# A change to a kernel

A Trainium2 kernel in raw Bass. Each change is traced through the code before it is run; then its result is given, and at the end why.

## The inputs

From the reference program:

~~~python
D_MODEL = 1024
BATCH = 1
SEQ = 256
DEPTH = 2
GRID_W = 64
CTX_LEN = 256
D_FF = ((8 * D_MODEL // 3 + 255) // 256) * 256
HALF_STEP = 0.5
N_MOD = 9
RMS_EPS = 1e-6
NEG_INF = -1e30
CONV_CH = D_MODEL // 4
CONV_K = 3
POOL_CH = D_MODEL // 4
POOL_WINDOWS = (2, 4, 8, 16)
POOL_GROUP = POOL_CH // 4
NA_HEAD_DIM = 64
NA_CH = D_MODEL // 2
NA_HEADS = NA_CH // NA_HEAD_DIM
NA_KH_MAX = 8
NA_KW = 16
NA_QC = 16
NA_KB = NA_QC + NA_KW - 1
D_MIX = CONV_CH + POOL_CH + NA_CH
OFF_B = CONV_CH
OFF_C = 2 * CONV_CH
OFF_P = 3 * CONV_CH
OFF_Q = 3 * CONV_CH + POOL_CH
OFF_K = OFF_Q + NA_CH
OFF_V = OFF_K + NA_CH
D_IN = OFF_V + NA_CH
HEAD_DIM = 64
SWA_Q_HEADS = 8
SWA_KV_HEADS = 2
SWA_WINDOW = 128
SB_HEADS = 8
SB_Q_BLOCK = 128
MOBA_HEADS = 8
MOBA_BLOCK = 256
MOBA_TOPK = 3
MOBA_Q_CHUNK = 16
BRANCH_WIDTH = 512
N_BRANCHES = 3
D_FF_2 = 2816
CONV_WIDTH = 3
ROPE_THETA = 10000.0
D_IN_2 = sum(IN_SIZES)
_drawn_inputs = setup_inputs
def setup_inputs(seed=0):
    out = dict(first_inputs(seed))
    for name, value in second_inputs(seed + 1).items():
        if name != "x":
            out[name + "_2"] = value
    return out
def setup_inputs(seed=0):
    import zlib
    import numpy as np
    out = dict(_drawn_inputs(seed))
    spreads = {}
    factors = {'b_mod': 2.696,
     'norm_g': 3.592,
     'rpb': 8.0,
     'norm_mix_2': 3.762,
     'sinks_2': 7.261,
     'norm_ffn_2': 2.798,
     'conv_b_2': 5.707,
     'norm_final_2': 2.822}
    for name, (base, spread) in spreads.items():
        noise = np.random.default_rng([zlib.crc32(name.encode()), seed]).standard_normal(out[name].shape)
        drawn = base * np.exp(spread * noise) if base else spread * noise
        out[name] = __import__('jax').numpy.asarray(drawn.astype(out[name].dtype))
    for name, factor in factors.items():
        out[name] = (out[name] * factor).astype(out[name].dtype)
    return out
~~~

## The kernel

This version passes the check below. Parts that the changes do not touch are left out, as marked.

~~~python
import concourse.bass as bass
from concourse import mybir
from contextlib import ExitStack
import numpy as np
F32 = mybir.dt.float32
F32R = mybir.dt.float32r
ALU = mybir.AluOpType
ACT = mybir.ActivationFunctionType
AX = mybir.AxisListType
P = 128
D = 1024
KD = D // P
# ... lines 13 to 76 left out
        self.kind, self.n, self.k, self.width, self.source, self.start = kind, n, k, width, source, start
        self.more = more
        self.quads = more.get("quads", False)
        self.stride = 4
def build_program(nc, x, c, ctx, c_ctx, w_mod, b_mod, norm_g, ffn_w_in, ffn_w_out, w_in, conv_w, pool_w,
                  pool_scale, rpb, w_out, final_g, norm_mix_2, w_in_2, b_gate_2, sinks_2, w_branch_2,
                  w_out_2, norm_ffn_2, w_up_2, conv_w_2, conv_b_2, w_down_2, norm_final_2, consts, out):
    K = 1024
# ... lines 85 to 141 left out
    sq = fixed("sq", [P, 2, 512], F32, region["scr"] + 8 * K)
# ... lines 143 to 150 left out
    ones = small("ones", [P, P])
# ... lines 152 to 195 left out
    def vec(name, index, n=1):
        i = vec_at[name] + index
        return vecs[:, bass.ds(i, n)] if not isinstance(i, int) else vecs[:, i:i + n]
    def table(name):
        a, b = CONST_COLS[name]
        return const[:, a:b]
    ident, rot, tri = table("ident"), table("rot"), table("tri")
    psum = nc.alloc_psum_tensor("psum", [P, 8, 512], F32)
    bank = [psum[:, b, :] for b in range(8)]
    STAT = bank[4]
    STATS = [bank[4], bank[6]]
    MISC, OUT = bank[2], bank[3]
    score2, turn2 = psum[:, 4:6, :], psum[:, 6:8, :]
    BIAS_BANKS = (3, 6, 7)
    def sem(name):
        return nc.alloc_semaphore(name)
    raw_in = [sem(f"raw_in{slot}") for slot in range(SLOTS)]
    s_ident = sem("s_ident")
    s_tables = sem("s_tables")
    s_rows_first = sem("s_rows_first")
    s_rows = sem("s_rows")
    s_tok = sem("s_tok")
    s_bias = sem("s_bias")
    s_small = sem("s_small")
    hi_done = sem("hi_done")
    lo_done = sem("lo_done")
    acc_done = sem("acc_done")
    acc_free = sem("acc_free")
    quad_in = [sem("quad_in0"), sem("quad_in1")]
    quad_first_in = [[sem(f"quad_first_in{q}_{half}") for half in range(2)] for q in range(3)]
    quad_pe = sem("quad_pe")
    quad_rows = sem("quad_rows")
    quad_turned = sem("quad_turned")
    quad_summed = sem("quad_summed")
    mod_ready = sem("mod_ready")
    mod_step = sem("mod_step")
    silu_done = sem("silu_done")
    g_hi_done = sem("g_hi_done")
    g_lo_done = sem("g_lo_done")
    conv1_done = sem("conv1_done")
    g_mul_done = sem("g_mul_done")
# ... lines 237 to 242 stand in the diff
    diag_done = sem("diag_done")
    rstd_spread = sem("rstd_spread")
    xg_hi = sem("xg_hi")
    xg_lo = sem("xg_lo")
    gain_done = sem("gain_done")
    stat_mixed = sem("stat_mixed")
    rs_done = sem("rs_done")
    rs_copied = sem("rs_copied")
    half_done = sem("half_done")
    half_free = sem("half_free")
    n_mul = sem("n_mul")
    n_aff = sem("n_aff")
    h_hi_done = sem("h_hi_done")
    h_lo_done = sem("h_lo_done")
    memset_done = sem("memset_done")
    init_t = sem("init_t")
    init_copy = sem("init_copy")
    bias_done = sem("bias_done")
    bias_pe = sem("bias_pe")
    mix_pe = sem("mix_pe")
    mix_act = sem("mix_act")
    mix_dve = sem("mix_dve")
    vt_t = sem("vt_t")
    misc_read = sem("misc_read")
    sc_done = sem("sc_done")
    mask_done = sem("mask_done")
    max_step = sem("max_step")
    max_done = sem("max_done")
    sink_neg = sem("sink_neg")
    sink_ready = sem("sink_ready")
    exp_done = sem("exp_done")
    inv_step = sem("inv_step")
    p_ready = sem("p_ready")
    pt_done = sem("pt_done")
    pt_copy = sem("pt_copy")
    pv_done = sem("pv_done")
    o_step = sem("o_step")
    o_done = sem("o_done")
    sb_scores = sem("sb_scores")
    sb_remain = sem("sb_remain")
    sb_scaled = sem("sb_scaled")
# ... lines 284 to 297 left out
    final_t = sem("final_t")
    final_copy = sem("final_copy")
    s_store = sem("s_store")
    plan = []
    units = [0]
    hidden = [0]
    quads = [START_QUADS]
    splits = [0]
    GLU_TILES = 2 * DEPTH * FT
    def gemm(kind, n, k, width, source, **more):
        ph = Phase(kind, n, k, width, source, units[0], **more)
        ph.g0 = hidden[0]
        ph.gm0 = hidden[0] - GLU_TILES
        ph.h0 = splits[0] - KD
        if kind == "branch":
            ph.merge0 = 8 * ph.more["layer"]
            ph.h0 = splits[0]
            splits[0] += KD
        if kind in ("glu", "conv_glu"):
            hidden[0] += n // 2
        if ph.quads:
            ph.quad0 = quads[0]
            quads[0] += n // 4
        units[0] += n
        if plan and plan[-1][0] == "norm" and plan[-1][1]["kind"] in ("plain", "double"):
            ph.more["raw_first"] = nm = plan[-1][1]
            nm["next"] = ph
        if plan and plan[-1][0] == "norm" and plan[-1][1].get("halves"):
            ph.more["halved"] = nm = plan[-1][1]
            nm["next"] = ph
        moving = more.get("moving", "h")
        follows_norm = bool(plan) and plan[-1][0] == "norm"
        if moving == "merged" or kind == "store" and follows_norm:
            ph.joint = 3
        elif moving == "g" or kind in ("glu", "conv_glu") and follows_norm:
            ph.joint = 2
        else:
            ph.joint = 0
        plan.append(("gemm", ph))
        return ph
    n_norm = [0]
# ... lines 339 to 344 stand in the diff
    def norm(kind, **more):
        nm = dict(kind=kind, r=n_norm[0], h0=splits[0], a0=affines[0], f0=shifts[0], x0=raws[0], rs0=rs_count[0],
                  sq0=sets["sq"], add0=sets["add"], set0=sets["set"], root0=sets["root"], half0=sets["half"], **more)
# ... lines 348 to 354 stand in the diff
            sets["half"] += 4
            before = [ph for what, ph in plan if what == "gemm"][-1]
            before.more["halves"] = nm
            nm["before"] = before
            nm["tile"] = T_half[1 if before.more["moving"] == "y" else 0]
            splits[0] += KD
            affines[0] += KD
        if kind != "final":
            splits[0] += KD
            affines[0] += KD
            if kind == "mod":
                shifts[0] += 0 if halves else KD
            else:
                raws[0] += KD
                rs_count[0] += 4 * (more["gain"][0] == "norm_ffn")
                before = [ph for what, ph in plan if what == "gemm"][-1]
                before.more["raw_split"] = nm
        plan.append(("norm_stats", nm))
        if more.get("ahead"):
            plan.append(("quads", None))
            plan.append(("mod_read", (0, "scale")))
        plan.append(("norm", nm))
        n_norm[0] += 1
    def kpc(w2d):
        return w2d.rearrange("(k p) c -> p k c", p=P)
    def pair_source(w, third):
        view = kpc(w)
        def source(i, v):
            return view[:, :, bass.ds(v // 2 * DFF + third * 1024 + i * 256 + v % 2 * P, P)]
        return source
    def tile_source(w, tiles):
        view = kpc(w)
        def source(i, v):
            f = tiles[4 * i + v]
            return view[:, :, f * P:f * P + P]
        return source
    def plain_source(w, col0=0, k0=0, k=KD):
        view = kpc(w)
        def source(i, v):
            return view[:, k0:k0 + k, bass.ds(col0 + i * 512 + v * P, P)]
        return source
    def ffn(width, w1, w2, seg, stats, conv_layer=None, quads_at=(), then_read={}):
        for third, tiles in enumerate(THIRDS):
            gemm("glu" if conv_layer is None else "conv_glu", 2 * tiles, KD, width,
                 pair_source(w1, third), pair=True, layer=conv_layer, third=third, quads=("glu", third) in quads_at)
            for read in then_read.get(third, ()):
                plan.append(("mod_read", read))
            gemm("residual", KD, tiles, width, plain_source(w2, 0, third * 8, tiles), seg=seg,
                 stats=stats and third == 2, moving="g", norm_next=n_norm[0], hidden_end=hidden[0],
                 quads=("residual", third) in quads_at)
    for layer in range(DEPTH):
        last = layer == DEPTH - 1
        if not last:
            plan.append(("tokens", None))
# ... lines 409 to 412 left out
        else:
            norm("mod", width=512, seg=layer * 3, halves=True)
            ffn(512, ffn_w_in[layer, 0], ffn_w_out[layer, 0], layer * 3, True, quads_at=(("glu", 0), ("glu", 1)),
                then_read={1: ((4, "scale"), (4, "gate"), (5, "scale"), (5, "gate"))})
        if not last:
            plan.append(("tables", None))
        norm("mod", width=512, seg=layer * 3 + 1, halves=True)
        if last:
            gemm("store", 4, KD, S, plain_source(w_in[layer], 1024), moving="h", dst="U", f0=8, scale_first=True)
            gemm("store", 4, KD, 512, plain_source(w_in[layer], 1536), moving="h", dst="U", f0=12)
        else:
            gemm("store", 8, KD, 512, plain_source(w_in[layer], 1024), moving="h", dst="U", f0=8, scale_first=True)
        width = S if last else 512
        tiles = (16, 17, 18, 19, 6, 7, 0, 1, 4, 5, 2, 3)
        fill = gemm("fill", 12, KD, width, tile_source(w_in[layer], tiles), moving="h", dst="U", tiles=tiles,
                    widths=(512,) * 4 + (width,) * 8)
        mixed = dict(layer=layer, streams=1 if last else 2, fill=fill)
        plan.append(("mixers", mixed))
        attend = dict(block=1, layer=layer, streams=1 if last else 2, fill=fill, mixed=mixed)
        plan.append(("attend", attend))
        attend["after"] = gemm("residual", KD, KD, width, plain_source(w_out[layer]), seg=layer * 3 + 1, stats=True,
                               moving="y", norm_next=n_norm[0], attend=attend)
        norm("mod", width=width, seg=layer * 3 + 2, halves=not last)
# ... lines 436 to 438 left out
    for layer in range(DEPTH):
        norm("double" if layer == 0 else "plain", gain=("norm_mix", layer * KD))
        gemm("store", SWA_TILES, KD, S, plain_source(w_in_2[layer]), moving="h", dst="U2", f0=0)
        fill = gemm("fill", N_QKV - SWA_TILES + N_GATE, KD, S, plain_source(w_in_2[layer], SWA_TILES * P), moving="h", dst="U2",
                    tiles=tuple(range(SWA_TILES, N_QKV + N_GATE)), widths=(S,) * (N_QKV - SWA_TILES + N_GATE), layer=layer)
        plan.append(("attend", dict(block=2, layer=layer, streams=1, fill=fill)))
# ... lines 445 to 447 left out
        gemm("branch", 12, 4, S, branch_source, layer=layer)
        gemm("residual", KD, KD, S, plain_source(w_out_2[layer]), seg=None, stats=True, moving="merged",
             norm_next=n_norm[0])
        norm("plain", gain=("norm_ffn", layer * KD))
        ffn(S, w_up_2[layer], w_down_2[layer], None, True, conv_layer=layer)
    norm("final", gain=("norm_final", 0))
# ... lines 454 to 559 left out
    for kind, ph in plan:
# ... lines 561 to 571 left out
        for what, arg in ph["items"]:
# ... lines 573 to 611 left out
    for kind, ph in plan:
        if kind == "gemm" and ph.kind == "branch":
# ... lines 614 to 633 left out
        ph = at_["fill"]
# ... lines 635 to 639 left out
        what, hp = j["what"], j["pair"]
# ... lines 641 to 646 left out
    def quad_weights(q0, i, half):
        if isinstance(i, int):
# ... lines 649 to 653 left out
    def gain_of(nm, k):
        if nm["kind"] == "double":
            return gain2[:, k:k + 1]
        return vec(nm["gain"][0], nm["gain"][1] + k)
    def spread_of(nm):
        return STAT[:, S:2 * S] if nm["kind"] == "double" else STAT[:, 0:S]
    def stat_width(nm):
        return 512 if nm["kind"] == "double" else nm.get("width", S)
# ... lines 662 to 675 left out
    def at_least(eng, semaphore, value):
        if isinstance(value, int) and value <= 0:
# ... lines 678 to 683 left out
        if ph.kind in ("glu",) or (m == "h" and ph.more.get("dst") == "U"):
# ... lines 685 to 691 left out
    def _(sp):
# ... lines 693 to 717 left out
        for kind, ph in plan:
# ... lines 719 to 722 left out
            if kind != "gemm":
                continue
            def body(i, first, last, n_units=ph.stride):
                for u in range(n_units):
                    load(ph, i, u)
                    if u == 2 and ph.start == 0 and first:
                        for half in range(2):
                            sp.dma_start(quad_ring[half][:, :, :], quad_weights(3, 0, half)).then_inc(quad_in[half], 16)
                if ph.quads:
                    load_quad(ph.quad0, i)
            steps, left = phase_steps(ph)
            if ph.kind in ("branch", "fill"):
                for i in range(steps):
                    body(i, i == 0, i == steps - 1)
            else:
                repeat(sp, steps, body)
            if left:
                body(steps, False, True, left)
        sp.wait_ge(final_copy, 4)
        sp.dma_start(out.rearrange("b (t p) d -> p (b t) d", p=P), tokens_out[:, :, :]).then_inc(s_store, 16)
        sp.wait_ge(s_store, 16)
    @blk.scalar
    def _(act):
        def split_ahead(ph, u, i):
            t = ph.start + u + AHEAD + ph.stride * i
            slot = (ph.start + u + AHEAD) % SLOTS
            if isinstance(t, int) and t >= total:
                return
            act.wait_ge(raw_in[slot], 16 * ((ph.start + u + AHEAD) // SLOTS + 1) + 16 // SLOTS * ph.stride * i)
            at_least(act, acc_done, t - 3)
            act.activation(w_hi[:, slot, :], raw[:, slot, :], ACT.Copy).then_inc(hi_done, 1)
        act.wait_ge(init_copy, 1)
        act.wait_ge(memset_done, 3)
        for s, name in enumerate(("c", "c_ctx")):
            ins = act.activation(c_pad[:, :, s], vec(name, 0, KD), ACT.Silu)
        ins.then_inc(c_ready, 1)
        def act_tokens():
            act.activation(warm[:, 0:1], eps[:, 0:1], ACT.Sqrt)
            for f in range(KD):
                act.wait_ge(init_copy, f + n_row_tiles + 1)
                square(0, f, X[:, f, :])
        def act_quads():
            for t in range(AHEAD):
# ... lines 766 to 772 stand in the diff
            else:
                act.wait_ge(sq_added, k + norms[r]["add0"] - 2)
            ins = act.activation(sq[:, k % 2, 0:src.shape[-1]], src, ACT.Square)
            if gain is not None:
                ins = act.activation(sq[:, k % 2, S:2 * S], src, ACT.Square, scale=gain)
            ins.then_inc(sq_done, 1)
        def square_half(nm, s, k):
            before = nm["before"]
            if s == 0:
                act.wait_ge(half_free, nm["half0"] + k - 3)
            else:
                act.wait_ge(acc_free, before.start + k + 1)
            act.wait_ge(sq_added, nm["add0"] + (k - 2 if k < 6 or s == 0 else k + 1))
            act.activation(sq[:, k % 2, s * S:s * S + S], X[:, k, s * S:s * S + S], ACT.Square).then_inc(sq_done, 1)
        def root_half(nm, s):
            act.wait_ge(stat_done, nm["set0"] + s + 1)
            act.activation(rstd_tok[:, 2 * s:2 * s + 2], STATS[s][:, 0:2], ACT.Sqrt, scale=1.0 / D, bias=eps[:, 0:1]) \
               .then_inc(rms_done, 1)
        def high_half(nm, s, k):
            seg = nm["seg"]
            act.wait_ge(n_mul, nm["a0"] + KD * s + k + 1)
            act.activation(H_hi[:, k, s * S:s * S + S], nm["tile"][:, k, :], ACT.Identity,
                           bias=modv[:, seg, 0, k, s:s + 1]).then_inc(h_hi_done, 1)
        def residual_halves(ph):
            nm = ph.more["halves"]
            split_ahead(ph, 0, 1)
            act.wait_ge(acc_free, ph.start + 4)
            square(nm["r"], 3, X[:, 3, 0:ph.width])
            for k in range(4, KD):
                square_half(nm, 0, k)
            root_half(nm, 0)
            split_ahead(ph, 1, 1)
            square_half(nm, 1, 4)
            split_ahead(ph, 2, 1)
            square_half(nm, 1, 5)
            high_half(nm, 0, 0)
            high_half(nm, 0, 1)
            split_ahead(ph, 3, 1)
            square_half(nm, 1, 6)
            high_half(nm, 0, 2)
            high_half(nm, 0, 3)
# ... lines 814 to 819 left out
        def act_gemm(ph):
            k = ph.kind
            squares = k == "residual" and ph.more["stats"]
            def square_after(f):
# ... lines 824 to 826 left out
                square(ph.more["norm_next"], f, src, vec("final_g", f) if nm and nm["kind"] == "double" else None)
                if nm:
                    if nm["kind"] == "double":
# ... lines 830 to 888 left out
            elif "halves" in ph.more:
# ... lines 890 to 895 left out
            if squares and "halves" not in ph.more:
# ... lines 897 to 906 left out
        def act_norm_stats(nm):
            r, width = nm["r"], nm.get("width", S)
            if nm.get("halves"):
# ... lines 910 to 913 left out
            act.wait_ge(stat_done, nm["set0"] + 1)
            if nm["kind"] == "double":
                act.wait_ge(stat_mixed, 1)
            ins = act.activation(rstd_tok[:, 0:width // P], STAT[:, 0:width // P], ACT.Sqrt, scale=1.0 / D, bias=eps[:, 0:1])
            if nm["kind"] == "double":
                ins = act.activation(rstd_tok[:, 2:4], rstd_tok[:, 2:4], ACT.Sqrt, scale=1.0 / D, bias=eps2[:, 0:1])
            ins.then_inc(rms_done, 1)
        def act_norm(nm):
            r, width = nm["r"], nm.get("width", S)
            if nm.get("halves"):
# ... lines 924 to 934 left out
            elif nm["kind"] in ("plain", "double"):
# ... lines 936 to 1000 left out
        def act_sb_log(z):
            j = z["pair"]
            act.wait_ge(sb_log, z["log0"] + 8 + j)
            act.activation(sb_e[j][:, :, :], sb_e[j][:, :, :], ACT.Ln, bias=ones[:, 0:1]).then_inc(sb_log, 1)
# ... lines 1005 to 1032 left out
        for kind, ph in plan:
# ... lines 1034 to 1037 left out
            elif kind == "gemm" and ph.kind != "fill":
# ... lines 1039 to 1046 left out
    def _(dve):
        def split_ahead(ph, u, i):
            t = ph.start + u + AHEAD + ph.stride * i
            slot = (ph.start + u + AHEAD) % SLOTS
            if isinstance(t, int) and t >= total:
# ... lines 1052 to 1073 left out
        def quad_sums(q):
# ... lines 1075 to 1078 left out
            dve.tensor_reduce(dst, src, AX.X, ALU.add).then_inc(quad_summed, 1)
# ... lines 1080 to 1089 left out
        def dve_mod(seg, part):
# ... lines 1091 to 1095 left out
            for s in range(2):
                ins = dve.tensor_tensor(dst[:, :, s], dst[:, :, s], vec("b_mod", layer * 72 + i * 24 + a0 * KD, n), ALU.add)
# ... lines 1098 to 1101 left out
            if part == "scale":
                for s in range(2):
                    ins = dve.scalar_tensor_tensor(modv[:, seg, 1, :, s], modv[:, seg, 1, :, s], 1.0,
                                                   vec("norm_g", layer * 24 + i * 8, KD), ALU.add, ALU.mult)
# ... lines 1106 to 1115 left out
        def raw_low(ph, f):
            nm = ph.more["raw_split"]
            src = X[:, f, 0:S] if nm["kind"] == "double" else X2[:, f, :]
            dve.wait_ge(xg_hi, nm["x0"] + f + 1)
            if nm["kind"] == "double":
# ... lines 1121 to 1123 left out
        def evict_half(ph, nm, s, u):
# ... lines 1125 to 1130 left out
            dve.scalar_tensor_tensor(X[:, f, cols], o[:, cols], modv[:, ph.more["seg"], 2, f, s:s + 1], X[:, f, cols],
                                     ALU.mult, ALU.add).then_inc(half_free if s == 0 else acc_free, 1)
        def diag_half(nm, s):
            cols = slice(2 * s, 2 * s + 2)
            dve.wait_ge(rms_done, nm["set0"] + s + 1)
            dve.reciprocal(rstd_tok[:, cols], rstd_tok[:, cols]).then_inc(rstd_done, 1)
            dve.wait_ge(rstd_done, nm["root0"] + s + 1)
            for tb in (2 * s, 2 * s + 1):
                ins = dve.tensor_scalar(rstd_diag[:, tb, :], ident, rstd_tok[:, tb:tb + 1], None, ALU.mult)
            ins.then_inc(diag_done, 1)
        def scale_half(nm, s, k):
            seg = nm["seg"]
            if k == 0:
                dve.wait_ge(rstd_spread, nm["set0"] + s + 1)
# ... lines 1145 to 1149 left out
        def low_half(nm, s, k):
            cols = slice(s * S, s * S + S)
            dve.wait_ge(h_hi_done, nm["h0"] + KD * s + k + 1)
            dve.scalar_tensor_tensor(H_lo[:, k, cols], nm["tile"][:, k, :], modv[:, nm["seg"], 0, k, s:s + 1],
                                     H_hi[:, k, cols].bitcast(F32), ALU.add, ALU.subtract).then_inc(h_lo_done, 1)
        def residual_halves(ph):
            nm = ph.more["halves"]
# ... lines 1157 to 1180 left out
        def dve_gemm(ph):
# ... lines 1182 to 1191 left out
            def step(i, first, last, n_units=ph.stride):
# ... lines 1193 to 1196 left out
                for u in range(n_units):
# ... lines 1198 to 1210 left out
                    elif k == "conv_glu":
# ... lines 1212 to 1218 left out
                        dve.scalar_tensor_tensor(dst[:, 1:S], bank[b][:, 0:S - 1],
                                                 vec("conv_w_2", (layer * 3 + 1) * 2 * FT + f), dst[:, 1:S],
                                                 ALU.mult, ALU.add).then_inc(conv1_done, 1)
                        dve.wait_ge(conv1_done, m + 1)
                        dve.scalar_tensor_tensor(dst[:, 2:S], bank[b][:, 0:S - 2],
                                                 vec("conv_w_2", layer * 3 * 2 * FT + f), dst[:, 2:S],
                                                 ALU.mult, ALU.add).then_inc(acc_free, 1)
# ... lines 1226 to 1230 left out
                    elif k == "residual":
                        f = 4 * i + u
                        dve.wait_ge(acc_done, t + 1)
                        if ph.more["seg"] is None:
                            dve.tensor_tensor(X2[:, f, :], bank[b][:, 0:S], X2[:, f, :], ALU.add).then_inc(acc_free, 1)
                        else:
                            for s in range(width // S):
                                cols = slice(s * S, s * S + S)
                                ins = dve.scalar_tensor_tensor(X[:, f, cols], bank[b][:, cols],
                                                               modv[:, ph.more["seg"], 2, f, s:s + 1], X[:, f, cols],
                                                               ALU.mult, ALU.add)
# ... lines 1242 to 1254 left out
                    elif k == "branch":
# ... lines 1256 to 1262 left out
                        else:
                            dve.tensor_tensor(tmp, bank[b][:, :], g, ALU.mult).then_inc(acc_free, 1)
                            dve.wait_ge(acc_free, t + 1)
                            dve.tensor_tensor(m, m, tmp, ALU.add).then_inc(merge_step, 1)
# ... lines 1267 to 1275 left out
            elif "halves" in ph.more:
# ... lines 1277 to 1284 left out
        def dve_norm_stats(nm):
            r, width = nm["r"], stat_width(nm)
            if nm.get("halves"):
# ... lines 1288 to 1291 left out
            if nm["kind"] == "double":
                dve.wait_ge(stat_done, nm["set0"] + 1)
                dve.tensor_scalar(rstd_tok[:, 2:4], STAT[:, 0:2], EPS, None, ALU.mult).then_inc(rstd_done, 1)
                dve.wait_ge(rstd_done, nm["root0"] + 1)
                dve.tensor_tensor(rstd_tok[:, 2:4], rstd_tok[:, 2:4], STAT[:, 2:4], ALU.add).then_inc(stat_mixed, 1)
            dve.wait_ge(rms_done, nm["set0"] + 1)
            dve.reciprocal(rstd_tok[:, 0:width // P], rstd_tok[:, 0:width // P]).then_inc(rstd_done, 1)
            dve.wait_ge(rstd_done, nm["root0"] + (2 if nm["kind"] == "double" else 1))
            for tb in range(width // P):
                ins = dve.tensor_scalar(rstd_diag[:, tb, :], ident, rstd_tok[:, tb:tb + 1], None, ALU.mult)
            ins.then_inc(diag_done, 1)
        def dve_norm(nm):
            width, kind = nm.get("width", S), nm["kind"]
            if nm.get("halves"):
# ... lines 1306 to 1311 left out
            dve.wait_ge(rstd_spread, nm["set0"] + 1)
            if kind == "mod":
                dve.wait_ge(mod_ready, 2 * nm["seg"] + 1)
                m0 = nm["f0"]
                for k in range(KD + 2):
                    if k < KD:
                        dve.tensor_tensor(T1[:, k, 0:width], X[:, k, 0:width], STAT[:, 0:width], ALU.mult) \
# ... lines 1319 to 1322 left out
            elif kind == "final":
                name, at0 = nm["gain"]
                for k in range(KD):
                    dve.scalar_tensor_tensor(T2[:, k, :], X2[:, k, :], vec(name, at0 + k), STAT[:, 0:S],
                                             ALU.mult, ALU.mult).then_inc(final_mul, 1)
            else:
                dve.tensor_copy(spread_copy[:, :], spread_of(nm)).then_inc(rs_copied, 1)
                for k in range(KD):
                    src = X[:, k, 0:S] if kind == "double" else X2[:, k, :]
                    dve.scalar_tensor_tensor(T2[:, k, :], src, gain_of(nm, k), spread_of(nm), ALU.mult, ALU.mult).then_inc(n_mul, 1)
        def dve_renorm():
            for k in range(KD):
                dve.scalar_tensor_tensor(X2[:, k, :], X[:, k, 0:S], vec("final_g", k), STAT[:, 0:S],
                                         ALU.mult, ALU.mult).then_inc(final_mul, 1)
        def dve_conv_in(mx):
# ... lines 1338 to 1341 left out
            for j in range(2):
# ... lines 1343 to 1345 left out
                dve.scalar_tensor_tensor(y[:, :, 1:S], z[:, :, 0:S - 1], vec("conv_w", layer * 6 + j), y[:, :, 1:S],
                                         ALU.mult, ALU.add).then_inc(mix_dve, 1)
                dve.wait_ge(mix_dve, d0 + 2 * j + 2)
                dve.scalar_tensor_tensor(y[:, :, 0:S - 1], z[:, :, 1:S], vec("conv_w", layer * 6 + 4 + j), y[:, :, 0:S - 1],
                                         ALU.mult, ALU.add).then_inc(mix_dve, 1)
# ... lines 1351 to 1384 left out
        def dve_rope_add(at_, r):
# ... lines 1386 to 1388 left out
            dve.tensor_tensor(U2[:, t0:t0 + w, :], U2[:, t0:t0 + w, :], rope_t[:, 0:w, :], ALU.add).then_inc(rope_dve, 1)
# ... lines 1390 to 1397 left out
        def dve_scores(at_, j):
            n, c0, what, pair = j["n"], j["c0"], j["what"], j["pair"]
            dve.wait_ge(sc_done, n + 1)
            if what == "near":
# ... lines 1402 to 1404 left out
                dve.tensor_tensor(score2[:, :, 0:S], score2[:, :, 0:S],
                                  bias_t[:, 2 * pair:2 * pair + 2, rr:rr + 4, :].rearrange("p h r k -> p h (r k)"),
                                  ALU.add).then_inc(mask_done, 1)
# ... lines 1408 to 1412 left out
            else:
                mask = table("m_band" if what == "swa" else "m_causal").unsqueeze(1).to_broadcast([P, 2, 384])
                dve.scalar_tensor_tensor(score2[:, :, 0:384], score2[:, :, 0:384], SCALE, mask, ALU.mult, ALU.add) \
# ... lines 1416 to 1431 left out
        def dve_weights(j):
# ... lines 1433 to 1435 left out
            if what == "swa":
                dve.tensor_tensor(row_sum[:, c0:c0 + 4], row_sum[:, c0:c0 + 4], sink_e[:, c0:c0 + 4], ALU.add) \
# ... lines 1438 to 1462 left out
        def dve_sb_scores(z):
# ... lines 1464 to 1467 left out
            dve.scalar_tensor_tensor(sb_z[:, z["pair"], :, :], score2[:, :, 0:384], SCALE, mask, ALU.mult, ALU.add) \
               .then_inc(sb_scaled, 1)
        def dve_sb_log(z):
            j = z["pair"]
            dve.wait_ge(sb_log, z["log0"] + 8 + j + 1)
            dve.scalar_tensor_tensor(sb_e[j][:, :, :], sb_z[:, j, :, :], 0.0, sb_e[j][:, :, :], ALU.max, ALU.add) \
# ... lines 1474 to 1516 left out
        for kind, ph in plan:
# ... lines 1518 to 1524 left out
            elif kind == "gemm" and ph.kind != "fill":
                dve_gemm(ph)
                if "raw_first" in ph.more and ph.more["raw_first"]["kind"] == "double":
# ... lines 1528 to 1534 left out
        for q in range(4):
            dve.wait_ge(final_t, q + 1)
            tb, fh = q // 2, q % 2
            dve.tensor_copy(tokens_out[:, tb, fh * 512:fh * 512 + 512], bank[q][:, :]).then_inc(final_copy, 1)
    @blk.gpsimd
    def _(pool):
        pool.memset(ones[:, :], 1.0)
# ... lines 1542 to 1554 left out
                                  ap=[[1, 64], [31, 6], [1, 64]])
                    pool.dma_start(bias_t[64 * b:64 * b + 64, h, :, :], src).then_inc(s_bias, 16)
        pool.wait_ge(memset_done, 3)
        pool_w_load(0)
        bias_load(0)
        def square_sum(r, width):
            nm = norms[r]
            at_least(pool, stat_done, nm["set0"])
            for k in range(1, KD - 1):
                pool.wait_ge(sq_done, nm["sq0"] + k + 1)
                if k > 1:
                    pool.wait_ge(sq_added, nm["add0"] + k - 1)
                pool.tensor_tensor(sq_sum[:, 0:width], sq[:, 0, 0:width] if k == 1 else sq_sum[:, 0:width],
                                   sq[:, k % 2, 0:width], ALU.add).then_inc(sq_added, 1)
        def square_sum_halves(nm):
            at_least(pool, stat_done, nm["set0"])
            for k in range(1, 4):
                pool.wait_ge(sq_done, nm["sq0"] + k + 1)
                if k > 1:
                    pool.wait_ge(sq_added, nm["add0"] + k - 1)
                pool.tensor_tensor(sq_sum[:, :], sq[:, 0, :] if k == 1 else sq_sum[:, :], sq[:, k % 2, :], ALU.add) \
                    .then_inc(sq_added, 1)
            for s in range(2):
                cols = slice(s * S, s * S + S)
                for k in range(4, KD - 1):
                    pool.wait_ge(sq_done, nm["sq0"] + 4 * s + k + 1)
                    pool.wait_ge(sq_added, nm["add0"] + 3 * s + k - 1)
                    pool.tensor_tensor(sq_sum[:, cols], sq_sum[:, cols], sq[:, k % 2, cols], ALU.add).then_inc(sq_added, 1)
        def pool_gemm(ph):
            k, width = ph.kind, ph.width
            if k in ("glu", "conv_glu"):
                hi, lo = (G_hi, G_lo) if k == "glu" else (G2_hi, G2_lo)
                def step(i, first, last):
                    for e in range(2):
                        g = ph.g0 + 2 * i + e
                        pool.wait_ge(g_hi_done, g + 1)
                        pool.tensor_tensor(lo[:, 2 * i + e, 0:width], g32[:, e, 0:width],
                                           hi[:, 2 * i + e, 0:width].bitcast(F32), ALU.subtract).then_inc(g_lo_done, 1)
                repeat(pool, phase_steps(ph)[0], step)
            elif k == "residual" and ph.more["stats"]:
                nm = ph.more.get("raw_split")
# ... lines 1596 to 1601 stand in the diff
                    for e in range(2):
                        f = 2 * u + e
                        pool.wait_ge(h_hi_done, ph.h0 + 2 * u + 2)
                        pool.tensor_tensor(H2_lo[:, f, :], merged[:, f, :], H2_hi[:, f, :].bitcast(F32),
                                           ALU.subtract).then_inc(h_lo_done, 1)
        def pool_mixers(mx):
            streams = mx["streams"]
            n = [mx["pool0"]]
            def step(ins):
                ins.then_inc(mix_pool, 1)
                n[0] += 1
                pool.wait_ge(mix_pool, n[0])
            pool.wait_ge(acc_free, mx["unit_of"][7])
            pool.wait_ge(s_tables, 16)
            for s in range(streams):
                a, pad = s * S, 12
                step(pool.memset(pool_a[:, :, :], 0.0))
                step(pool.memset(pool_b[:, :, :], 0.0))
                step(pool.tensor_copy(pool_a[:, :, pad:pad + S], U[:, 6:8, a:a + S]))
                ic = table("inv_count").rearrange("p (j t) -> p j t", t=S)
                src, dst = pool_a, pool_b
                for g, (left, right, lo_, hi_) in enumerate(((1, 0, 1, 280), (1, 1, 2, 279), (2, 2, 4, 277), (4, 4, 8, 272))):
                    step(pool.tensor_tensor(dst[:, :, lo_:hi_], src[:, :, lo_ - left:hi_ - left],
                                           src[:, :, lo_ + right:hi_ + right], ALU.add))
                    rows_ = slice(HD * (g % 2), HD * (g % 2) + HD)
                    step(pool.tensor_tensor(pool_c[rows_, s, g // 2, :], dst[rows_, g // 2, pad:pad + S], ic[rows_, g // 2, :],
                                           ALU.mult))
                    src, dst = dst, src
                step(pool.tensor_tensor(pool_c[:, s, :, :], pool_c[:, s, :, :], U[:, 6:8, a:a + S], ALU.subtract))
                assert n[0] == mx["q_pool"][s]
        def pool_rope(r):
            w, t0 = len(r["tiles"]), r["tiles"][0]
            cos = table("cos").unsqueeze(1).to_broadcast([P, w, S])
            pool.wait_ge(rope_pe, r["r"] + 1)
            pool.tensor_tensor(U2[:, t0:t0 + w, :], U2[:, t0:t0 + w, :], cos, ALU.mult).then_inc(rope_pool, 1)
        def pool_norm(nm):
            kind, width = nm["kind"], nm.get("width", S)
            if kind != "final" and not nm.get("halves"):
                src, hi, lo = (T1, H_hi, H_lo) if kind == "mod" else (T2, H2_hi, H2_lo)
                for k in range(KD):
                    pool.wait_ge(h_hi_done, nm["h0"] + k + 1)
                    pool.tensor_tensor(lo[:, k, 0:width], src[:, k, 0:width], hi[:, k, 0:width].bitcast(F32),
                                       ALU.subtract).then_inc(h_lo_done, 1)
        for kind, ph in plan:
            if kind == "tokens":
                square_sum(0, 512)
            elif kind == "gemm" and ph.kind != "fill":
# ... lines 1649 to 1665 left out
    def _(pe):
# ... lines 1667 to 1671 left out
        def pe_tokens():
# ... lines 1673 to 1676 left out
            for f in range(KD):
                if f >= 4:
                    pe.wait_ge(init_copy, n_row_tiles + f - 3)
                for tb in range(4):
                    ins = pe.transpose(bank[f % 4][:, tb * P:tb * P + P], tokens_in[:, tb, f * P:f * P + P], ident)
# ... lines 1682 to 1714 left out
        spread_read = []
# ... lines 1716 to 1723 left out
        def residual_halves(ph):
            nm, kk = ph.more["halves"], ph.k
# ... lines 1726 to 1745 left out
        def step_halved(ph):
# ... lines 1747 to 1755 left out
            for s in range(streams):
                final = s == streams - 1
                first = nm["h0"] + KD * s + 1
                if s == 0:
# ... lines 1760 to 1769 left out
                    for k in range(4, KD):
                        pe.wait_ge(h_lo_done, first + k)
                        for u in range(3):
                            ins = half_unit(0, u, k)
                            if final and k == KD - 1:
# ... lines 1775 to 1780 left out
                    if final:
# ... lines 1782 to 1791 left out
                    for u in range(2, 4):
                        if ph.quads and u == 3:
                            pe_quad_turn(ph.quad0)
                        for k in range(KD):
                            ins = half_unit(s, u, k)
                        ins.then_inc(acc_done, 1)
        def stats_half(nm, s):
            pe.wait_ge(sq_added, nm["add0"] + 6 + 3 * s)
            for tb in range(2):
                pe.matmul(STATS[s][:, tb:tb + 1], sq_sum[:, s * S + tb * P:s * S + tb * P + P], ones[:, 0:1], start=tb == 0, stop=False)
            pe.wait_ge(sq_done, nm["sq0"] + 8 + 4 * s)
            for tb in range(2):
                ins = pe.matmul(STATS[s][:, tb:tb + 1], sq[:, 1, s * S + tb * P:s * S + tb * P + P], ones[:, 0:1],
                                start=False, stop=tb == 1)
            ins.then_inc(stat_done, 1)
        def spread_half(nm, s):
            pe.wait_ge(diag_done, nm["set0"] + s + 1)
            pe.matmul(STATS[s][:, 0:S], ones[:, :], rstd_diag[:, 2 * s:2 * s + 2, :], start=True, stop=True) \
              .then_inc(rstd_spread, 1)
            if s == 1:
                spread_read.append((n_mul, nm["a0"] + 2 * KD))
        def pe_gemm(ph):
            width, kk = ph.width, ph.k
            m = ph.more.get("moving", "h")
            if ph.kind == "branch":
                pe.wait_ge(o_done, ph.more["outs"])
            def step(i, first, last, n_units=ph.stride):
                raw = ph.more.get("raw_first") if first else None
                if ph.kind == "branch":
                    xh, xl = O_hi, O_lo
                elif raw:
                    xh, xl = XG_hi, XG_lo
                elif m != "y":
                    xh, xl = moving_of(ph)
                for u in range(n_units):
                    t = ph.start + u + ph.stride * i
                    b = (ph.start + u) % 4
                    v = u
                    b_w = b
                    if ph.quads and u == 1:
                        pe_ring_quad(ph.quad0 + i)
# ... lines 1833 to 1838 stand in the diff
                            pe.wait_ge(acc_free, ph.start - 2)
                            if ph.more["seg"] is not None:
                                pe.wait_ge(silu_done, ph.more["hidden_end"])
                            order = [(v, k) for v in range(joint) for k in range(kk - 2)] + \
                                    [(v, k) for k in range(kk - 2, kk) for v in range(joint)]
                        else:
                            at_least(pe, acc_free, ph.start - (1 if m == "merged" else 0))
                            order = [(v, k) for k in range(kk) for v in range(joint)]
                        for v, k in order:
                            if raw and v == 0:
                                if k == 2:
                                    pe_stats(raw)
                                if k == 5:
                                    pe_spread(raw)
                                pe.wait_ge(xg_lo, raw["x0"] + k + 1)
                            elif v == 0:
                                pe.wait_ge(*moving_wait(ph, k))
                            wh, wl = (w[:, (b + v) % 4, k * P:k * P + P] for w in (w_hi, w_lo))
                            o = bank[(b + v) % 4][:, 0:width]
                            pe.matmul(o, wh, xh[:, k, 0:width], start=k == 0, stop=False)
                            pe.matmul(o, wl, xh[:, k, 0:width], start=False, stop=False)
                            ins = pe.matmul(o, wh, xl[:, k, 0:width], start=False, stop=k == kk - 1)
                            if k == kk - 1:
                                ins.then_inc(acc_done, 1)
                        continue
                    if u < joint:
                        continue
                    if first and m == "y" and u < Y_JOINT:
                        continue
                    pe.wait_ge(lo_done, t + 1)
                    if first or ph.more.get("pair"):
                        value = ph.start + ph.stride * i - (2 if v == 0 and not (first and ph.kind == "branch") else 0)
                    else:
                        value = t - 3
                    at_least(pe, acc_free, value)
                    if ph.kind == "branch":
                        for half in range(2):
                            for k in range(kk):
                                wh = w_hi[:, b, k * 256 + half * P:k * 256 + half * P + P]
                                wl = w_lo[:, b, k * 256 + half * P:k * 256 + half * P + P]
                                o = bank[b][:, half * S:half * S + S]
                                pe.matmul(o, wh, xh[:, 4 * i + k, :], start=k == 0, stop=False)
                                pe.matmul(o, wl, xh[:, 4 * i + k, :], start=False, stop=False)
                                ins = pe.matmul(o, wh, xl[:, 4 * i + k, :], start=False, stop=k == kk - 1)
                    elif m == "y":
                        for k in range(kk):
                            ins = y_product(ph, bank[b], b_w, k, k == 0, k == kk - 1)
                    else:
                        for k in range(kk):
                            if v == 0 and (first and moving_wait(ph, k) or after_raw(ph, i)):
                                pe.wait_ge(*moving_wait(ph, k))
                            wh, wl = w_hi[:, b_w, k * P:k * P + P], w_lo[:, b_w, k * P:k * P + P]
                            o = bank[b][:, 0:width]
                            pe.matmul(o, wh, xh[:, k, 0:width], start=k == 0, stop=False)
                            pe.matmul(o, wl, xh[:, k, 0:width], start=False, stop=False)
                            ins = pe.matmul(o, wh, xl[:, k, 0:width], start=False, stop=k == kk - 1)
                    ins.then_inc(acc_done, 1)
            n4, left = phase_steps(ph)
            if ph.kind == "branch":
                for i in range(n4):
                    step(i, i == 0, i == n4 - 1)
            elif "raw_first" in ph.more and n4 > 2:
                step(0, True, False)
                step(1, False, False)
                with pe.Fori(2, n4) as i:
                    step(i, False, False)
            elif "halves" in ph.more:
                step(0, True, False)
                residual_halves(ph)
            elif "halved" in ph.more:
                step_halved(ph)
                if n4 == 2:
                    step(1, False, True)
                elif n4 > 2:
                    with pe.Fori(1, n4) as i:
                        step(i, False, False)
            else:
                repeat(pe, n4, step)
            if left:
# ... lines 1918 to 1925 stand in the diff
            for tb in range(width // P):
                pe.matmul(STAT[:, tb:tb + 1], sq_sum[:, tb * P:tb * P + P], ones[:, 0:1], start=tb == 0, stop=False)
            pe.wait_ge(sq_done, nm["sq0"] + KD)
            for tb in range(width // P):
                ins = pe.matmul(STAT[:, tb:tb + 1], sq[:, 1, tb * P:tb * P + P], ones[:, 0:1], start=False,
                                stop=tb == width // P - 1)
            ins.then_inc(stat_done, 1)
        def pe_spread(nm):
            width = stat_width(nm)
            pe.wait_ge(diag_done, nm["set0"] + 1)
            pe.matmul(STAT[:, 0:width], ones[:, :], rstd_diag[:, 0:width // P, :], start=True, stop=True) \
              .then_inc(rstd_spread, 1)
            if nm["kind"] == "mod":
                spread_read.append((n_mul, nm["a0"] + KD))
            elif nm["kind"] != "final":
                spread_read.append((acc_free, nm["next"].start + 4))
        def pe_norm_stats(nm):
            if "next" not in nm:
                pe_stats(nm)
                pe_spread(nm)
        def pe_norm(nm):
            if nm["kind"] == "final":
                pe.wait_ge(acc_free, total)
                for q in range(4):
                    tb, fh = q // 2, q % 2
                    pe.wait_ge(final_mul, KD + KD)
                    for f4 in range(4):
                        ins = pe.transpose(bank[q][:, f4 * P:f4 * P + P], T2[:, fh * 4 + f4, tb * P:tb * P + P], ident)
                    ins.then_inc(final_t, 1)
        def pe_pooled(at_):
            mx = at_["mixed"]
            pe.wait_ge(s_small, 16 + 64 * (mx["layer"] + 1))
            pe.wait_ge(exp_done, at_["jobs"][-1]["n"] + 1)
            for s in range(mx["streams"]):
                pe.wait_ge(mix_pool, mx["q_pool"][s])
                for j in range(2):
                    pe.matmul(bank[4 + s][:, j * S:j * S + S], pool_bd[:, j, :], pool_c[:, s, j, :], start=True, stop=True) \
                      .then_inc(mix_pe, 1)
        def pe_mix_step(at_, k):
            ph, mx = at_["after"], at_["mixed"]
            if k >= 4:
# ... lines 1967 to 2006 left out
        def pe_turn_v(at_, j):
# ... lines 2008 to 2012 left out
            for tile in tiles:
                for tb in range(4 if at_["block"] == 1 else 2):
                    ins = pe.transpose(MISC[:, col:col + P], src[:, tile, tb * P:tb * P + P], ident)
# ... lines 2016 to 2103 left out
        def pe_sb_remain(at_, z):
# ... lines 2105 to 2109 left out
            for e in range(2):
                x_ = sb_e[z["pair"]][:, e, :]
                pe.matmul(turn2[:, e, 0:S], tri, x_[:, 0:S], start=True, stop=False)
                pe.matmul(turn2[:, e, P:S], ones[:, :], x_[:, S:384], start=False, stop=True)
# ... lines 2114 to 2154 left out
        for kind, ph in plan:
# ... lines 2156 to 2159 left out
            elif kind == "gemm" and ph.kind != "fill":
# ... lines 2161 to 2186 left out
~~~

## The check

Each version is built for the chip and then run in the instruction-level simulator with its race detector on. The run must end, and the outputs must be finite and agree with the reference within bounds. A version can fail by a data race, a semaphore race, a deadlock, NaN or inf, wrong values, a read of memory that it has not written, or a refusal by the build. The simulator fills memory that was never written with NaN and refuses most reads of bytes that still belong to an earlier tile. The race detector takes semaphore waits and drains, with what follows from them, as order. Queue order serves between TensorE's matmuls and transposes, except in the row-tile case below; on another engine it does not order a compute instruction's write after an earlier compute instruction's read, whatever the distance. It also counts as data races, when nothing orders them, two engines on one PSUM bank and 32-partition quadrant, reads included; two matmuls from different row tiles of one tiling mode into one bank and quadrant; and two Pool instructions in which different Q7 cores both read or both write the same 16 partitions, the cores being counted from each operand's start partition. A wait on an engine's compute instruction covers its earlier compute instructions. Most reads of SBUF or PSUM bytes last written under another tensor's name are refused, padding included.

## Change 1, to the kernel above

~~~diff
--- before.py
+++ after.py
@@ -237,6 +237,7 @@
     conv0_done = sem("conv0_done")
     sq_done = sem("sq_done")
     sq_added = sem("sq_added")
+    tile_stat = sem("tile_stat")
     stat_done = sem("stat_done")
     rms_done = sem("rms_done")
     rstd_done = sem("rstd_done")
@@ -339,6 +340,7 @@
     affines = [0]
     shifts = [0]
     norms = []
+    tile_stats = [0]
     sets = dict(sq=0, add=0, set=0, root=0, half=0)
     raws = [0]
     rs_count = [0]
@@ -348,7 +350,12 @@
         norms.append(nm)
         halves = more.get("halves", False)
         sets["sq"] += 12 if halves else KD
-        sets["add"] += 9 if halves else KD - 2
+        summed = kind in ("plain", "double", "final")
+        if summed:
+            nm["ts0"] = tile_stats[0]
+            tile_stats[0] += KD - 1
+            [ph for what, ph in plan if what == "gemm"][-1].more["summed"] = nm
+        sets["add"] += 9 if halves else 0 if summed else KD - 2
         sets["set"] += 2 if halves else 1
         sets["root"] += 2 if halves or kind == "double" else 1
         if halves:
@@ -766,7 +773,12 @@
                 act.wait_ge(raw_in[t], 16)
                 act.activation(w_hi[:, t, :], raw[:, t, :], ACT.Copy).then_inc(hi_done, 1)
         def square(r, k, src, gain=None):
-            if isinstance(k, int):
+            if "ts0" in norms[r]:
+                if k >= 2:
+                    act.wait_ge(tile_stat, norms[r]["ts0"] + k - 1)
+                else:
+                    act.wait_ge(stat_done, norms[r]["set0"])
+            elif isinstance(k, int):
                 at_least(act, sq_added, norms[r]["add0"] + (k - 2 if k > 2 else k // 2))
                 if k == 1:
                     at_least(act, stat_done, norms[r]["set0"])
@@ -1596,6 +1608,8 @@
                 if "halves" in ph.more:
                     square_sum_halves(ph.more["halves"])
                     return
+                if "summed" in ph.more:
+                    return
                 square_sum(ph.more["norm_next"], stat_width(nm) if nm else width)
             elif k == "branch":
                 for u in range(4):
@@ -1833,6 +1847,8 @@
                     if ph.quads and u == 3:
                         pe_quad_turn(ph.quad0 + i)
                     joint = ph.joint if first else 0
+                    if "summed" in ph.more and 4 * i + u >= 2:
+                        tile_sums(ph.more["summed"], 4 * i + u - 2)
                     if joint and u == 0:
                         pe.wait_ge(lo_done, t + joint)
                         if m == "g":
@@ -1918,8 +1934,21 @@
                 step(n4, False, True, left)
         def after_raw(ph, i):
             return "raw_first" in ph.more and isinstance(i, int) and i == 1
+        def tile_sums(nm, f):
+            if f == 0:
+                pe.wait_ge(*spread_read[-1])
+            pe.wait_ge(sq_done, nm["sq0"] + f + 1)
+            n = stat_width(nm) // P
+            for tb in range(n):
+                ins = pe.matmul(STAT[:, tb:tb + 1], sq[:, f % 2, tb * P:tb * P + P], ones[:, 0:1], start=f == 0 and tb == 0,
+                                stop=f == KD - 1 and tb == n - 1)
+            ins.then_inc(stat_done if f == KD - 1 else tile_stat, 1)
         def pe_stats(nm):
             width = stat_width(nm)
+            if "ts0" in nm:
+                tile_sums(nm, KD - 2)
+                tile_sums(nm, KD - 1)
+                return
             if spread_read:
                 pe.wait_ge(*spread_read[-1])
             pe.wait_ge(sq_added, nm["add0"] + KD - 2)
~~~

### Trace

1. The hunks in order.
   - New semaphore `tile_stat`.
   - New plan counter `tile_stats`.
   - `norm()`: for plain, double and final it sets `ts0`, adds 7 to the counter, marks the last planned gemm with `more["summed"]`, and stops advancing `sets["add"]`.
   - ACT `square`: new waits on `tile_stat` or `stat_done` before writing `sq`.
   - `pool_gemm`: returns without `square_sum` for a summed residual.
   - PE `step`: calls `tile_sums(nm, 4*i+u-2)` before unit bodies.
   - PE `tile_sums` is new, writing STAT (bank 4) from `sq`; `pe_stats` finishes tiles 6 and 7.

2. Which gemms carry `summed`? A double or plain norm_mix or the final norm follows an `ffn`, whose last gemm is the third-2 residual with `stats` true. The norm_ffn follows the merged residual, also with stats true. The printed order puts a residual of n = KD = 8 before each. The ffn call in lines 436 to 438 is not printed, but `norm_next` and the old path needed the same residual. Marking is at plan time, so it precedes emission on all engines.

3. Is `4 * i + u >= 2` legal if `i` is a loop register, and likewise `if k >= 2` in `square`? `repeat` is left out. A residual has two steps of stride 4. The last residual of the program relies on `isinstance(t, int) and t >= total` in `split_ahead` to stop at the end of the units, which works only if the second step has an integer `i`. A two-step phase is therefore unrolled on ACT and DVE, and PE calls the same `repeat`. The comparison sees integers.

4. Count the tiles. First step: u=2 gives f=0, u=3 gives f=1. Second step: u=0..3 give f=2..5. `pe_stats` then gives f=6 and f=7. Eight tiles; f=0..6 increment `tile_stat` seven times, matching `KD - 1`, and f=7 increments `stat_done` once, matching `sets["set"] += 1`. For joint=2 or joint=3 the call stands above `if u < joint: continue`, so u=2 of a merged residual still runs tile 0, after the joint units were issued at u=0.

5. Does `square` protect the two `sq` slots? `square(k)` for k≥2 waits for `ts0+k-1`, which is the completion of f=k-2, the previous reader of slot k%2. For k=2 that is ts0+1 (f=0); for k=7 ts0+6 (f=5). For k=0 and 1 it waits for `stat_done` at set0, the end of the earlier norm's stats. For an earlier summed norm that covers its f=6 and f=7. For the earlier mod norm, `pe_stats` waits on `sq_added` for add0+6 before its stat increment, so Pool's read of slot 0 is covered too. PE reads after `sq_done >= sq0+f+1`. Both directions hold.

6. Could this cycle? PE before unit k needs `square(k-2)`. That needs the eviction of tile k-2, whose matmuls PE issued earlier, and tile f=k-4, also earlier on PE. The remaining question is ACT's own queue: `split_ahead` waits on `acc_done >= t - 3`, the unit that used the same weight slot. The nearby `residual_halves` issues the next unit's split and then square 3, a lag of one unit. The general ACT loop is left out. With that lag the split asks at most for a unit issued before the tile sum that needs the square: for u=3, square(2) is needed before unit 4, while the split needs units up to 2 or 3. No cycle appears in the printed lines.

7. The following gemm: `pe_stats(raw)` at k=2 waits for squares 6 and 7. Square 7 waits for f=5, issued before unit 7 of the residual. Square 6 waits for f=4, before unit 6. Neither depends on f=6. The `xg_lo` waits at k=0 and 1 concern tiles 0 and 1, so they do not close a loop either. For the final norm, `pe_norm_stats` runs `pe_stats` because `next` is absent, again after unit 7.

8. Is bank 4 free as early as unit 2 of the residual? f=0 waits on `spread_read[-1]`. For the merged residual that is `acc_free` at the store's start+4; DVE's `dve_norm` reads of STAT stand earlier in its queue. Attention also uses bank 4 as `score2`, and the branch gemm waits on `o_done` for all outputs before the residual begins; branch and residual products use banks 0 to 3. `dve_renorm` reads STAT after the double norm's store, well before attention's end and the merged residual. For the ffn residual the wait is on conv_glu's start+4, or on the last mod norm's `n_mul`. `spread_read` is not empty, as mod norms precede. The quad helpers' bodies are left out; the shown mod reads for layer-1 segments are planned in layer 0, so no shown reader of bank 4 falls inside the interval.

9. Do the open accumulation columns survive? The Trainium skill on PSUM says a `first_mm` matmul clears the bits of the whole 2 KiB bank over the written quadrants, and that a later write without it overwrites where the bit is clear and adds where it is set. Only f=0, tb=0 has start. M is 128, so all four quadrants clear. Column 1 at f=0 then overwrites; f=1..7 add. For double, four columns work the same. Intervening matmuls write banks 0 to 3, so their starts do not clear bank 4. `pe_spread` issues its own start after `diag_done`, which follows the reads of the sums.

10. Operands: `sq[:, f%2, tb*P:...]` fp32 [128,128] and `ones[:, 0:1]` are what the old last-tile matmul used. For double, ACT fills columns S:2S before `sq_done`; with width 256 only columns 0:256 are read, which ACT wrote. Summing eight tiles on PE instead of one Pool sum plus one tile gives the same total apart from rounding.

11. Removed Pool adds: `sets["add"]` no longer advances, and no later mod norm exists after the double, so `add0` stays consistent. The first mod norms keep their `square_sum`. `sq_added` waits shown on ACT are bypassed for norms with `ts0`, and `pe_stats` returns before its own. Nothing shown waits for the missing increments. `tile_stat` and `stat_done` are both incremented only by PE, in order.

12. Weighing: the riskiest access is the early STAT write at f=0 in a bank also used by attention and spreads; it is closed by `pe.wait_ge(*spread_read[-1])` together with the branch's `o_done` wait. Residual doubt sits in ACT's unprinted loop. A pass is forecast.

Verdict before the run: it passes the check (chance of passing: 80 in 100).

### Result

The version passed the check. It also gave the right result on a Trainium2 chip.

## Why change 1 passed

A near version deadlocked:

~~~text
DeadlockException: Deadlock detected!
simulate(): machine quiescent with 39 timeline(s) still parked — deadlock:
  core 0 I-11998: parked on SemWait { wait: SyncWait { sync_type: semaphore, id: 153, ant_name: Some("h_hi_done"), wait_mode: sem_ge_imm, wait_value: Some(105), wait_reg: None }, receive_overhead_ns: 35 }
  core 0 I-1615: parked on SemWait { wait: SyncWait { sync_type: semaphore, id: 112, ant_name: Some("lo_done"), wait_mode: sem_ge_imm, wait_value: Some(470), wait_reg: None }, receive_overhead_ns: 0 }
[cut]
~~~

From that version to this one:

~~~diff
--- before.py
+++ after.py
@@ -354,5 +354,5 @@
         if summed:
             nm["ts0"] = tile_stats[0]
-            tile_stats[0] += KD
+            tile_stats[0] += KD - 1
             [ph for what, ph in plan if what == "gemm"][-1].more["summed"] = nm
         sets["add"] += 9 if halves else 0 if summed else KD - 2
~~~

The place that could most easily have broken is the count behind `tile_stat`. `tile_sums` issues eight tiles per norm, but `ins.then_inc(stat_done if f == KD - 1 else tile_stat, 1)` sends the eighth increment to `stat_done`, so each summed norm raises `tile_stat` by 7. `tile_stats[0] += KD - 1` advances the base by the same 7. That agreement, in the code, decides the case.

In the near version the base advanced by 8. The first summed norm has ts0 = 0 and is unaffected. The second has ts0 = 8, while only 7 increments came before it. Its `square` at k=2 waits `tile_stat` for 8 + 1 = 9. At that point the first norm's 7 and tile 0 give 8, and tile 1 can bring 9, so this wait passes late instead of after tile 0. At k it needs k-1 tiles plus one more: tile k-1 rather than tile k-2. At k=7 it wants 14, which needs tile 6. That tile is issued only in `pe_stats`, at k == 2 of the next gemm's joint loop.

The message shows engines parked on `h_hi_done` and `lo_done`; it does not name `tile_stat` in the printed part. With each further norm the shortfall grows by one. At the third, ts0 is 16 against 14 increments, so `square` at k=2 waits for 17 and needs tile 2, which itself waits for that square: a closed loop between ACT and PE. The `h_hi_done` wait for 105 fits this place: counted over the plan, with 8 for the first mod norm that is not printed, `h0` of the third summed norm is 104. The parked waits are then downstream of that loop.

The trace in hindsight. Step 4 decided it: seven `tile_stat` increments against `KD - 1`, one `stat_done` against the set count; step 5 then closes the two `sq` slots with the right waits. Step 12 names the early STAT write as the riskiest access, while the near version failed on the counter. Step 2 rests on the left-out ffn call, step 3 on `repeat`, step 6 on ACT's general loop, and step 8 partly on left-out quad and attention bodies; the pass settles these for the simulator, and the chip result was also right. One sentence of step 8 is false: the shown mod reads for segments 4 and 5 are not planned in layer 0. They stand in the `else` branch, in the first `ffn` of layer 1. They still come before the residual that feeds the double norm, so the conclusion of the step holds.

To carry over. When a running base counts increments of a semaphore and the last increment of each group goes to another semaphore, check that the base advances by the number actually sent, and test the second and third groups, since the first starts at zero and hides the error and a shortfall of one may only make a wait late.
